# A change to a kernel

A Trainium2 kernel in Tile for eight cores. Each change is traced through the code before it is run; then its result is given, and at the end why.

## The inputs

From the reference program:

~~~python
D_MODEL = 1024
BATCH = 1
SEQ = 1024
DEPTH = 1
CHUNK = 64
N_MEM = 256
HEAD_DIM = 64
D_MIX = D_MODEL
FOX_HEADS = D_MIX // 2 // HEAD_DIM
CHK_HEADS = D_MIX // 2 // HEAD_DIM
D_FOX = FOX_HEADS * HEAD_DIM
D_CHK = CHK_HEADS * HEAD_DIM
LEFT_CHUNKS = 8
BAND = (LEFT_CHUNKS + 1) * CHUNK
MAX_REL = 128
N_REL = 2 * MAX_REL + 1
Q_BLOCK = 128
MEM_HEADS = 4
MEM_HEAD_DIM = D_MODEL // MEM_HEADS
D_FF = 4 * D_MODEL
EPS = 1e-6
D_IN = 3 * D_FOX + FOX_HEADS + 3 * D_CHK
kernel_name = 'hybrid_fox_chunkrel_memxattn_block'
_drawn_inputs = setup_float32
def setup_float32(seed: int = 0) -> dict:
    key = jax.random.key(0)
    ks = jax.random.split(key, 24)
    f32 = jnp.float32
    def w(k, shape, fan_in):
        return jax.random.normal(k, shape, f32) * fan_in ** -0.5
    def gain(k, n):
        return 1.0 + 0.05 * jax.random.normal(k, (DEPTH, n), f32)
    return {
        'x': jax.random.normal(ks[0], (BATCH, SEQ, D_MODEL), f32),
        'mem': jax.random.normal(ks[1], (BATCH, N_MEM, D_MODEL), f32),
        'w_in': w(ks[2], (DEPTH, D_MODEL, D_IN), D_MODEL),
        'b_fgt': 3.0 + 0.1 * jax.random.normal(ks[3], (DEPTH, FOX_HEADS), f32),
        'rel_bias': 0.2 * jax.random.normal(ks[4], (DEPTH, CHK_HEADS, N_REL), f32),
        'g_fox_out': gain(ks[5], D_FOX),
        'g_chk_out': gain(ks[6], D_CHK),
        'w_out': w(ks[7], (DEPTH, D_MIX, D_MODEL), D_MIX),
        'g_mix_pre': gain(ks[8], D_MODEL),
        'g_mix_post': gain(ks[9], D_MODEL),
        'g_mem_kv': gain(ks[10], D_MODEL),
        'w_mq': w(ks[11], (DEPTH, D_MODEL, D_MODEL), D_MODEL),
        'w_mk': w(ks[12], (DEPTH, D_MODEL, D_MODEL), D_MODEL),
        'w_mv': w(ks[13], (DEPTH, D_MODEL, D_MODEL), D_MODEL),
        'w_mo': w(ks[14], (DEPTH, D_MODEL, D_MODEL), D_MODEL),
        'g_mem_pre': gain(ks[15], D_MODEL),
        'g_mem_post': gain(ks[16], D_MODEL),
        'w_ff1': w(ks[17], (DEPTH, D_MODEL, D_FF), D_MODEL),
        'w_ff2': w(ks[18], (DEPTH, D_FF, D_MODEL), D_FF),
        'g_ff_pre': gain(ks[19], D_MODEL),
        'g_ff_post': gain(ks[20], D_MODEL),
    }
def setup_float32(seed=0):
    import zlib
    import numpy as np
    out = dict(_drawn_inputs(seed))
    spreads = {}
    factors = {}
    for name, (base, spread) in spreads.items():
        noise = np.random.default_rng([zlib.crc32(name.encode()), seed]).standard_normal(out[name].shape)
        drawn = base * np.exp(spread * noise) if base else spread * noise
        out[name] = __import__('jax').numpy.asarray(drawn.astype(out[name].dtype))
    for name, factor in factors.items():
        out[name] = (out[name] * factor).astype(out[name].dtype)
    return out
def setup_inputs():
    return {k: jnp.asarray(v).astype(jnp.bfloat16) for k, v in setup_float32(0).items()}
~~~

## The kernel

This version passes the check below.

~~~python
import contextlib
import concourse.bass as bass
from concourse import mybir
BF = mybir.dt.bfloat16
F32 = mybir.dt.float32
ACT = mybir.ActivationFunctionType
ALU = mybir.AluOpType
AX = mybir.AxisListType
EPS = 1e-6
NEG = -1e30
GROUPS = [list(range(8))]
def input_shard_spec():
    ab = ("core_a", "core_b")
    full = ("core_a", "core_b", "hbm")
    return {
        "mem": (None, "hbm", None),
        "w_mq": (None, None, ab),
        "w_mk": (None, None, ab),
        "w_mv": (None, None, ab),
        "w_mo": (None, ab, None),
        "rel_bias": (None, full, None),
        "b_fgt": (None, full),
    }
def kernel(tc, ins, outs):
    nc = tc.nc
    V, S, PE, G, SP = nc.vector, nc.scalar, nc.tensor, nc.gpsimd, nc.sync
    x = ins["x"][0]
    w_in = ins["w_in"][0].rearrange("(t p) c -> p t c", p=128)
    out = outs[0][0]
    S.preload_act_table_set("natural_log_exp_and_others")
    stack = contextlib.ExitStack()
    ET = mybir.EngineType
    with stack:
        stack.enter_context(tc.manual_schedule())
        pool = lambda name, bufs=1, **kw: stack.enter_context(tc.tile_pool(name=name, bufs=bufs, **kw))
        cst = pool("cst")
        big = pool("big")
        psl = pool("psl", bufs=8, space=bass.MemoryType.PSUM)
        K = 1024
        O_AB, O_E, O_WO, O_W1, O_T = 0, 32 * K, 68 * K, 84 * K, 148 * K
        def at(off, shape, dt, name):
            return big.tile(shape, dt, name=name, offset=off)
        def c(shape, dt, name):
            return cst.tile(shape, dt, name=name)
        def pl_():
            return psl.tile([128, 512], F32, name="pl")
        def plt():
            return psl.tile([128, 1024], BF, name="plt", tag="pl")
        def dep(a, b, why):
            tc.add_manual_dep(a.ins, b.ins.name,
                              mybir.DependencyInfo(mybir.DependencyClass.Sync, mybir.DependencyReason.DATA), reason=why)
        xs = [at(O_AB + 16 * K + 2 * K * i, [128, 1024], BF, "xt%d" % i) for i in range(8)]
        xT = at(O_AB, [128, 8, 1024], BF, "xT")
        for i in range(8):
            SP.dma_start(out=xs[i][:], in_=x[i * 128:(i + 1) * 128, :])
        gr = c([40, 128], BF, "gr")
        S.dma_start(out=gr[0:8, :], in_=ins["g_mix_pre"][0].rearrange("(t p) -> t p", p=128))
        trow = c([1, 257], BF, "trow")
        S.dma_start(out=trow[:], in_=ins["rel_bias"][0])
        pid = SP.partition_id()
        W = at(O_E, [128, 8, 386], BF, "W")
        for g in (0, 1, 2):
            SP.dma_start(out=W[:, :, g * 128:g * 128 + 64], in_=w_in[:, :, bass.ds(pid * 64 + g * 512, 64)])
            SP.dma_start(out=W[:, :, g * 128 + 64:g * 128 + 128], in_=w_in[:, :, bass.ds(pid * 64 + 1544 + g * 512, 64)])
            if g == 2:
                SP.dma_start(out=W[:, :, 384:385], in_=w_in[:, :, bass.ds(pid + 1536, 1)], allow_slow_non_contiguous=True)
        brow = c([128, 1], BF, "brow")
        SP.dma_start(out=brow[:], in_=ins["b_fgt"][0].partition_broadcast(128))
        epsc = c([128, 1], F32, "epsc")
        V.memset(epsc[:], EPS)
        ident = c([128, 128], BF, "ident")
        J = c([128, 128], BF, "J")
        Mf = c([128, 128], BF, "Mf")
        H4 = c([128, 128], BF, "H4")
        tri = c([128, 128], F32, "tri")
        ones = c([128, 128], F32, "ones")
        onec = c([128, 1], BF, "onec")
        o8 = c([128, 8], F32, "o8")
        ex = c([128, 9], F32, "ex")
        text = c([1, 400], BF, "text")
        gc = c([128, 8], F32, "gc")
        gc2 = c([128, 24], F32, "gc2")
        t256 = c([1, 1], F32, "t256")
        Hk = c([128, 256], BF, "Hk")
        ssq = c([128, 8], F32, "ssq")
        rs = c([128, 8], F32, "rs")
        dg = [c([128, 128], BF, "dg%d" % i) for i in range(4)]
        tdr = nc.dram_tensor("tdr", [1, 400], BF)
        o = O_T
        fqT = at(o, [128, 1024], BF, "fqT"); o += 2 * K
        fkT = at(o, [128, 1024], BF, "fkT"); o += 2 * K
        cqT = at(o, [128, 1024], BF, "cqT"); o += 2 * K
        ckT = at(o, [128, 1024], BF, "ckT"); o += 2 * K
        va = at(o, [128, 8, 4, 64], BF, "va"); o += 4 * K
        zk = at(o, [128, 8, 67], BF, "zk"); o += 1152
        junkv = at(o, [128, 1024], BF, "junkv")
        o_ys = o; o += 2 * K
        rcs = [at(o + 2 * K * k, [128, 512], F32, "rc%d" % k) for k in range(2)]; o += 4 * K
        pts = [at(o + K * k, [128, 512], BF, "pt%d" % k) for k in range(6)]; o += 6 * K
        yf = at(o, [128, 12, 128], BF, "yf"); o += 3 * K
        yc = at(o, [128, 12, 128], BF, "yc"); o += 3 * K
        pc = at(o, [128, 1024], F32, "pc"); o += 4 * K
        junka = at(o, [128, 1024], BF, "junka"); o += 2 * K
        G.memset(ident[:], 0.0)
        G.affine_select(out=ident[:], in_=ident[:], pattern=[[-1, 128]], compare_op=ALU.not_equal, fill=1.0, base=0, channel_multiplier=1)
        V.memset(text[:], 0.0)
        G.memset(J[:], 0.0)
        G.affine_select(out=J[:], in_=J[:], pattern=[[1, 128]], compare_op=ALU.not_equal, fill=1.0, base=-127, channel_multiplier=1)
        G.memset(Mf[:], 0.0)
        G.affine_select(out=Mf[:], in_=Mf[:], pattern=[[1, 128]], compare_op=ALU.is_ge, fill=NEG, base=-127, channel_multiplier=1)
        G.memset(H4[:], 0.0)
        G.memset(H4[64:128, 64:128], NEG)
        G.memset(tri[:], 1.0)
        G.affine_select(out=tri[:], in_=tri[:], pattern=[[1, 128]], compare_op=ALU.is_ge, fill=0.0, base=0, channel_multiplier=-1)
        G.memset(ckT[64:65, :], -1.0)
        G.memset(cqT[64:65, :], 0.0)
        def rsq(o_, i_, eps, scale=1.0):
            S.activation(out=o_, in_=i_, func=ACT.Ln, bias=eps, scale=scale)
            S.activation(out=o_, in_=o_, func=ACT.Exp, scale=-0.5)
        def sumsq(i):
            if i % 2 == 0 or i == 7:
                S.activation(out=junka[:], in_=xs[i][:], func=ACT.Square, scale=1.0 / 32, accum_out=ssq[:, i:i + 1])
            else:
                V.scalar_tensor_tensor(out=junkv[:], in0=xs[i][:], scalar=1.0 / 1024, in1=xs[i][:],
                                       op0=ALU.mult, op1=ALU.mult, accum_out=ssq[:, i:i + 1])
        def rsx(i):
            rsq(rs[:, i:i + 2], ssq[:, i:i + 2], epsc[:])
        def xpose(i):
            V.tensor_scalar(out=dg[i % 4][:], in0=ident[:], scalar1=rs[:, i:i + 1], scalar2=None, op0=ALU.mult)
            for h in range(2):
                tp = pl_()
                for d in range(4):
                    PE.matmul(tp[:, d * 128:(d + 1) * 128], lhsT=xs[i][:, (h * 4 + d) * 128:(h * 4 + d + 1) * 128], rhs=dg[i % 4][:], start=True, stop=True)
                tps[i, h] = tp
        tps = {}
        def xevac(i):
            for h in range(2):
                (S.copy if h else V.tensor_copy)(out=xT[:, h * 4:h * 4 + 4, i * 128:(i + 1) * 128], in_=tps[i, h][:].rearrange("p (t s) -> p t s", t=4))
        gps = plt()
        PE.transpose(gps[:, 0:8], gr[0:8, :], ident[0:8, 0:8])
        sumsq(0); sumsq(1)
        V.tensor_copy(t256[:], trow[0:1, 256:257])
        V.tensor_scalar(out=text[0:1, 0:257], in0=trow[:], scalar1=t256[:], scalar2=None, op0=ALU.subtract)
        V.tensor_copy(gc[:], gps[:, 0:8])
        G.dma_start(out=tdr[:, :], in_=text[:])
        rsx(0)
        sumsq(2); sumsq(3)
        xpose(0); xpose(1)
        rsx(2)
        xevac(0); xevac(1)
        sumsq(4); sumsq(5)
        xpose(2); xpose(3)
        rsx(4)
        xevac(2); xevac(3)
        sumsq(6); sumsq(7)
        xpose(4); xpose(5)
        rsx(6)
        xevac(4); xevac(5)
        xpose(6); xpose(7)
        xevac(6); xevac(7)
        G.dma_start(out=Hk[:], in_=bass.AP(tdr, 1, [[1, 128], [1, 256]]))
        gb = gc[:].unsqueeze(2)
        for g in range(3):
            w_ = 129 if g == 2 else 128
            G.tensor_tensor(out=W[:, :, g * 128:g * 128 + w_], in0=W[:, :, g * 128:g * 128 + w_], in1=gb.to_broadcast([128, 8, w_]), op=ALU.mult)
            if g == 0:
                G.memset(Hk[0:64, 0:64], NEG)
        G.memset(o8[:], 1.0)
        G.memset(ex[:], 0.0)
        G.memset(va[:, :, 1::2, :], 1.0)
        G.memset(ones[:], 1.0)
        G.memset(zk[:], 0.0)
        G.memset(fkT[64:96, :], 0.0)
        G.memset(fqT[64:96, :], 1.0)
        G.memset(fqT[96:97, :], 0.0)
        G.memset(fkT[96:97, :], -1.0)
        G.memset(onec[:], 1.0)
        gr2 = c([40, 128], BF, "gr2")
        for k, nm in enumerate(["g_mem_kv", "g_mem_pre"]):
            SP.dma_start(out=gr2[k * 8:(k + 1) * 8, :], in_=ins[nm][0].rearrange("(t p) -> t p", p=128))
        for m, nm in enumerate(["g_fox_out", "g_chk_out"]):
            SP.dma_start(out=gr2[16 + 4 * m:20 + 4 * m, :].rearrange("s (a p) -> s a p", a=2),
                         in_=ins[nm][0].rearrange("(a s p) -> s a p", a=2, s=4))
        o = O_E + 6400
        memt = at(o, [128, 1024], BF, "memt"); o += 2 * K
        wmk = at(o, [128, 8, 256], BF, "wmk"); o += 4 * K
        wmv = at(o, [128, 8, 256], BF, "wmv"); o += 4 * K
        wmq = at(o, [128, 8, 256], BF, "wmq"); o += 4 * K
        wmo = at(o, [128, 2, 1024], BF, "wmo"); o += 4 * K
        mT = at(o, [128, 8, 128], BF, "mT"); o += 2 * K
        kT = at(o, [128, 2, 128], BF, "kT"); o += 512
        vT = at(o, [128, 2, 128], BF, "vT"); o += 512
        wqT = at(o, [128, 2, 1024], BF, "wqT"); o += 4 * K
        assert o <= O_E + 32 * K
        ab = at(O_E + 32 * K, [128, 2048], BF, "ab")
        SP.dma_start(out=memt[:], in_=ins["mem"][0])
        for t_, nm in ((wmk, "w_mk"), (wmq, "w_mq"), (wmv, "w_mv"), (wmo, "w_mo")):
            SP.dma_start(out=t_[:], in_=ins[nm][0].rearrange("(t p) c -> p t c", p=128))
        wo = at(O_WO, [128, 8, 1024], BF, "wo")
        wsrc = ins["w_out"][0]
        for m in range(2):
            for a in range(2):
                SP.dma_start(out=wo[a * 64:(a + 1) * 64, m * 4:(m + 1) * 4, :],
                                           in_=wsrc[m * 512 + a * 256:m * 512 + (a + 1) * 256, :].rearrange("(s p) n -> p s n", p=64))
        xo = c([128, 1024], BF, "xo")
        SP.dma_start(out=xo[:], in_=x[bass.ds(pid * 128, 128), :])
        grow = {}
        for nm in ("g_mix_post", "g_mem_post", "g_ff_pre", "g_ff_post"):
            t_ = c([128, 1024], BF, "b" + nm)
            SP.dma_start(out=t_[:], in_=ins[nm][0].partition_broadcast(128))
            grow[nm] = t_
        ffl = []
        ffo = [O_W1 + 8 * K * k for k in range(8)] + [O_E + 8 * K * k for k in range(4)] + [O_WO, O_WO + 8 * K, O_AB, O_AB + 8 * K]
        def ffload(k, after=None):
            t_ = at(ffo[k], [128, 4096], BF, "ff%d" % k)
            if k < 8:
                d = SP.dma_start(out=t_[:].rearrange("p (t n) -> p t n", t=8),
                                 in_=ins["w_ff1"][0].rearrange("(t p) n -> p t n", p=128)[:, :, k * 512:(k + 1) * 512])
            else:
                kk = k - 8
                d = SP.dma_start(out=t_[:].rearrange("p (a n) -> p a n", a=4),
                                 in_=ins["w_ff2"][0][kk * 512:(kk + 1) * 512, :].rearrange("(a p) n -> p a n", p=128))
            if len(ffl) >= 2:
                dep(d, ffl[-2][1], "pace")
            if after is not None:
                dep(d, after, "hold")
            ffl.append((t_, d))
        fl = c([128, 8], F32, "fl")
        def vproj(j0):
            ps = pl_()
            for k in range(2):
                j = j0 + k
                for t in range(8):
                    PE.matmul(ps[:, k * 256:k * 256 + 129], lhsT=xT[:, t, j * 128:(j + 1) * 128], rhs=W[:, t, 256:385],
                              start=(t == 0), stop=(t == 7))
            pv = ps[:].rearrange("p (k c) -> p k c", k=2)
            S.copy(out=fl[:, j0:j0 + 2], in_=pv[:, :, 128])
            S.copy(out=va[:, j0:j0 + 2, 0::2, :], in_=pv[:, :, 0:128].rearrange("p k (a c) -> p k a c", a=2))
        def qkproj(g, h):
            cols = slice(h * 512, (h + 1) * 512)
            ps = pl_()
            for t in range(8):
                PE.matmul(ps[:], lhsT=W[:, t, g * 128:(g + 1) * 128], rhs=xT[:, t, cols], start=(t == 0), stop=(t == 7))
            if g == 0:
                V.tensor_scalar(out=cqT[0:64, cols], in0=ps[64:128, :], scalar1=0.125, scalar2=None, op0=ALU.mult)
                V.tensor_scalar(out=fqT[0:64, cols], in0=ps[0:64, :], scalar1=0.125, scalar2=None, op0=ALU.mult)
            else:
                S.copy(out=ckT[0:64, cols], in_=ps[64:128, :])
                S.copy(out=fkT[0:64, cols], in_=ps[0:64, :])
        bcol = c([128, 1], F32, "bcol")
        fb = c([128, 8], F32, "fb")
        fe = c([128, 8], F32, "fe")
        lf = c([128, 8], F32, "lf")
        nc8 = c([128, 8], F32, "nc8")
        def gate1():
            V.tensor_copy(bcol[:], brow[:])
            V.tensor_scalar(out=fb[:], in0=fl[:], scalar1=bcol[:], scalar2=None, op0=ALU.add)
            V.scalar_tensor_tensor(out=fe[:], in0=fb[:], scalar=-1.0, in1=fb[:], op0=ALU.mult, op1=ALU.max)
            S.activation(out=fe[:], in_=fe[:], func=ACT.Exp, scale=-1.0)
            S.activation(out=fe[:], in_=fe[:], func=ACT.Ln, bias=1.0)
        def gate2():
            V.scalar_tensor_tensor(out=lf[:], in0=fb[:], scalar=0.0, in1=fe[:], op0=ALU.min, op1=ALU.subtract)
            V.tensor_tensor_scan(out=ex[:, 1:9], data0=o8[:], data1=lf[:], initial=0.0, op0=ALU.mult, op1=ALU.add)
        def gate3():
            cps = pl_()
            PE.matmul(cps[:, 0:8], lhsT=tri[:], rhs=lf[:], start=True, stop=False)
            PE.matmul(cps[:, 0:8], lhsT=ones[:], rhs=ex[:, 0:8], start=False, stop=True)
            V.tensor_scalar(out=nc8[:], in0=cps[:, 0:8], scalar1=-1.0, scalar2=None, op0=ALU.mult)
            V.tensor_copy(zk[:, :, 64], nc8[:])
            V.tensor_tensor(out=nc8[:], in0=nc8[:], in1=zk[:, :, 64], op=ALU.subtract)
            V.tensor_copy(zk[:, :, 65], nc8[:])
            V.tensor_tensor(out=zk[:, :, 66], in0=nc8[:], in1=zk[:, :, 65], op=ALU.subtract)
        def gate4():
            for h in range(2):
                ps = pl_()
                for k in range(4):
                    PE.matmul(ps[0:67, k * 128:(k + 1) * 128], lhsT=zk[:, 4 * h + k, :], rhs=ident[:], start=True, stop=True)
                S.copy(out=fkT[64:67, h * 512:(h + 1) * 512], in_=ps[64:67, :])
        mxf = c([128, 8], BF, "mxf")
        mxc = c([128, 8], BF, "mxc")
        mx2 = c([128, 16, 2], BF, "mx2")
        def rowmax(mx, t, base, n, qt, kt, kk, extra):
            cuts = [(0, n)] if n <= 512 else [(0, n - 512), (n - 512, n)]
            for i, (c0, c1) in enumerate(cuts):
                ps = pl_()
                ex_ = [e for e in extra if c0 <= e[0] < c1]
                PE.matmul(ps[:, 0:c1 - c0], lhsT=qt[0:kk, t * 128:(t + 1) * 128], rhs=kt[0:kk, base + c0:base + c1], start=True, stop=not ex_)
                for q, e in enumerate(ex_):
                    PE.matmul(ps[:, e[0] - c0:e[0] - c0 + 128], lhsT=e[1], rhs=J[:], start=False, stop=(q == len(ex_) - 1))
                dst = mx[:, t:t + 1] if len(cuts) == 1 else mx2[:, t + (8 if mx is mxc else 0), i:i + 1]
                V.reduce_max(out=dst, in_=ps[:, 0:c1 - c0], axis=AX.X)
            if t == 7:
                a = 12 if mx is mxc else 4
                V.reduce_max(out=mx[:, 4:8], in_=mx2[:, a:a + 4, :], axis=AX.X)
        def fmax(t):
            n = (t + 1) * 128
            rowmax(mxf, t, 0, n, fqT, fkT, 97, [(n - 128, Mf[:])])
        def cmax(t):
            lo = max(0, t - 4)
            n = (t + 1 - lo) * 128
            extra = [(n - 128, Hk[:, 0:128])]
            if t >= 1:
                extra.append((n - 256, Hk[:, 128:256]))
            if t >= 4:
                extra.append((0, H4[:]))
            rowmax(mxc, t, lo * 128, n, cqT, ckT, 65, extra)
        def mrow(mx, dst, row, g):
            ps = pl_()
            for k in range(4):
                t = 4 * g + k
                PE.matmul(ps[:, k * 128:(k + 1) * 128], lhsT=mx[:, t:t + 1].to_broadcast([128, 128]), rhs=ident[:], start=True, stop=True)
            S.copy(out=dst[row:row + 1, g * 512:(g + 1) * 512], in_=ps[row:row + 1, :])
        DIAG = [[(0, 0, 512, 0)], [(1, 128, 512, 0), (3, 384, 512, 384)], [(2, 256, 512, 0)]]
        FSL = {0: DIAG, 1: [[(j, 0, 512, 0)] for j in range(4)] + [[(j + 4, a, b, p) for (j, a, b, p) in s_] for s_ in DIAG]}
        CSL = {0: DIAG, 1: [[(3, 0, 512, 0)], [(4, 0, 512, 0)], [(2, 0, 384, 0), (0, 0, 128, 384)],
                            [(5, 128, 512, 0), (7, 384, 512, 384)], [(1, 0, 256, 0), (6, 256, 512, 256)]]}
        npt = [0]
        accs = {}
        queue = []
        def slot(kind, g, n):
            sl = (CSL if kind == "c" else FSL)[g]
            q0 = g * 512
            ps = pl_()
            tot = 0
            for (j, a, b, p) in sl[n]:
                adds = []
                for t in range(4 * g + a // 128, 4 * g + b // 128):
                    m = None
                    if kind == "f":
                        if t == j:
                            m = Mf[:]
                    elif t == j:
                        m = Hk[:, 0:128]
                    elif t == j + 1:
                        m = Hk[:, 128:256]
                    elif t == j + 4:
                        m = H4[:]
                    if m is not None:
                        adds.append((t * 128 - q0 - a + p, m))
                kt, qt, kk = (ckT, cqT, 65) if kind == "c" else (fkT, fqT, 97)
                PE.matmul(ps[:, p:p + b - a], lhsT=kt[0:kk, j * 128:(j + 1) * 128], rhs=qt[0:kk, q0 + a:q0 + b], start=True, stop=not adds)
                for i, (o_, m) in enumerate(adds):
                    PE.matmul(ps[:, o_:o_ + 128], lhsT=J[:], rhs=m, start=False, stop=(i == len(adds) - 1))
                tot = max(tot, p + b - a)
            pt = pts[npt[0] % 6]
            npt[0] += 1
            S.activation(out=pt[:, 0:tot], in_=ps[:, 0:tot], func=ACT.Exp)
            queue.append((kind, g, n, pt))
        def pv():
            kind, g, n, pt = queue.pop(0)
            sl = (CSL if kind == "c" else FSL)[g]
            if n == 0:
                accs[kind, g] = pl_()
            acc = accs[kind, g]
            v0 = 2 if kind == "c" else 0
            for i, (j, a, b, p) in enumerate(sl[n]):
                PE.matmul(acc[:, a:b], lhsT=va[:, j, v0:v0 + 2, :].rearrange("p a c -> p (a c)"), rhs=pt[:, p:p + b - a],
                          start=(n == 0 and i == 0), stop=(n == len(sl) - 1 and i == len(sl[n]) - 1))
            if n == len(sl) - 1:
                rc = rcs[g]
                p0 = 64 if kind == "c" else 0
                S.activation(out=rc[0:64, :], in_=acc[64:128, :], func=ACT.Ln)
                S.activation(out=rc[0:64, :], in_=rc[0:64, :], func=ACT.Exp, scale=-1.0)
                return V.tensor_tensor(out=ys[p0:p0 + 64, g * 512:(g + 1) * 512], in0=acc[0:64, :], in1=rc[0:64, :], op=ALU.mult)
        def mem0():
            mss = c([128, 1], F32, "mss")
            S.activation(out=junka[:], in_=memt[:], func=ACT.Square, scale=1.0 / 32, accum_out=mss[:])
            rsq(mss[:], mss[:], epsc[:])
            V.tensor_scalar(out=dg[0][:], in0=ident[:], scalar1=mss[:], scalar2=None, op0=ALU.mult)
        def mem1():
            gps = plt()
            PE.transpose(gps[:, 0:24], gr2[0:24, :], ident[0:24, 0:24])
            V.tensor_copy(gc2[:], gps[:, 0:24])
            for h in range(2):
                tp = pl_()
                for d in range(4):
                    dd_ = h * 4 + d
                    PE.matmul(tp[:, d * 128:(d + 1) * 128], lhsT=memt[:, dd_ * 128:(dd_ + 1) * 128], rhs=dg[0][:], start=True, stop=True)
                V.tensor_tensor(out=mT[:, h * 4:h * 4 + 4, :], in0=tp[:].rearrange("p (t s) -> p t s", t=4),
                                in1=gc2[:, h * 4:h * 4 + 4].unsqueeze(2).to_broadcast([128, 4, 128]), op=ALU.mult)
        def memkv(wt, dst):
            ps = pl_()
            for e in range(2):
                for t in range(8):
                    PE.matmul(ps[:, e * 128:(e + 1) * 128], lhsT=wt[:, t, e * 128:(e + 1) * 128], rhs=mT[:, t, :], start=(t == 0), stop=(t == 7))
            S.copy(out=dst[:].rearrange("p a b -> p (a b)"), in_=ps[:, 0:256])
        def memq(e):
            tp = plt()
            for d in range(8):
                PE.transpose(tp[:, d * 128:(d + 1) * 128], wmq[:, d, e * 128:(e + 1) * 128], ident[:])
            (S.copy if e else V.tensor_copy)(out=wqT[:, e, :], in_=tp[:])
        def memA(h):
            ps = pl_()
            for d in range(4):
                for e in range(2):
                    dd_ = h * 4 + d
                    PE.matmul(ps[:, d * 128:(d + 1) * 128], lhsT=wqT[:, e, dd_ * 128:(dd_ + 1) * 128], rhs=kT[:, e, :], start=(e == 0), stop=(e == 1))
            V.scalar_tensor_tensor(out=ab[:, h * 512:(h + 1) * 512].rearrange("p (t m) -> p t m", t=4), in0=ps[:].rearrange("p (t m) -> p t m", t=4), scalar=1.0 / 16,
                                   in1=gc2[:, 8 + h * 4:12 + h * 4].unsqueeze(2).to_broadcast([128, 4, 128]), op0=ALU.mult, op1=ALU.mult)
        def memB(hf):
            ps = pl_()
            for e in range(2):
                PE.matmul(ps[:], lhsT=vT[:, e, :], rhs=wmo[:, e, hf * 512:(hf + 1) * 512], start=(e == 0), stop=(e == 1))
            S.copy(out=ab[:, 1024 + hf * 512:1024 + (hf + 1) * 512], in_=ps[:])
        ys = at(o_ys, [128, 1024], BF, "ys")
        AB = at(O_AB, [128, 8, 2048], BF, "AB")
        def wofold(r):
            G.tensor_tensor(out=wo[:, r, :], in0=wo[:, r, :], in1=gc2[:, 16 + r:17 + r].to_broadcast([128, 1024]), op=ALU.mult)
        def a2a(p0, dst, sem):
            n = 0
            for b in range(2):
                n += cc.remote_dma_broadcast_einops(dst[b * 64:(b + 1) * 64, 4 - 4 * b:12 - 4 * b, :], ys[p0:p0 + 64, :], remote_sem=sem, rearrange="R p (S f) -> S p R f")
            return n
        qkproj(0, 0)
        qkproj(1, 0)
        qkproj(0, 1)
        cmax(0); cmax(1)
        qkproj(1, 1)
        cmax(2); cmax(3)
        mem0()
        vproj(0)
        vproj(2)
        mrow(mxc, cqT, 64, 0)
        vproj(4)
        slot("c", 0, 0)
        cmax(4)
        vproj(6)
        slot("c", 0, 1)
        mem1()
        gate1()
        cmax(5)
        slot("c", 0, 2)
        pv()
        memkv(wmk, kT)
        pv()
        gate2()
        cmax(6)
        memq(0)
        pv()
        gate3()
        cmax(7)
        memq(1)
        memkv(wmv, vT)
        mrow(mxc, cqT, 64, 1)
        memA(0); memA(1)
        gate4()
        memB(0); memB(1)
        coll = contextlib.ExitStack()
        cc = coll.enter_context(tc.collective(replica_groups=GROUPS, shared_outs=[AB[:], yf[:], yc[:]], sems=3))
        nAB = cc.remote_dma_broadcast_einops(AB[:], ab[:], remote_sem=cc.sems[0], repeat="R p f -> S p R f")
        slot("c", 1, 0)
        fmax(0); fmax(1)
        slot("c", 1, 1)
        pv()
        fmax(2)
        slot("c", 1, 2)
        pv()
        fmax(3)
        slot("c", 1, 3)
        pv()
        fmax(4)
        mrow(mxf, fqT, 96, 0)
        slot("c", 1, 4)
        ffload(0)
        pv()
        fmax(5)
        pv()
        for r in (4, 5, 6, 7):
            wofold(r)
        nC = a2a(64, yc, cc.sems[1])
        for r in range(4):
            wofold(r)
        slot("f", 0, 0)
        fmax(6)
        slot("f", 0, 1)
        pv()
        fmax(7)
        slot("f", 0, 2)
        pv()
        mrow(mxf, fqT, 96, 1)
        pv()
        slot("f", 1, 0)
        slot("f", 1, 1)
        slot("f", 1, 2)
        for n in range(3, 7):
            pv()
            slot("f", 1, n)
        pv()
        pv()
        pv()
        nF = a2a(0, yf, cc.sems[2])
        cc.wait_inc(cc.sems[0], nAB, acquire=[AB[:]])
        cc.wait_inc(cc.sems[1], nC, acquire=[yc[:]])
        cc.wait_inc(cc.sems[2], nF, acquire=[yf[:]])
        coll.close()
        o = O_T
        x1 = at(o, [128, 1024], F32, "x1"); o += 4 * K
        tt = at(o, [128, 1024], F32, "tt"); o += 4 * K
        tg = at(o, [128, 1024], BF, "tg"); o += 2 * K
        x1b = at(o, [128, 1024], BF, "x1b"); o += 2 * K
        o = O_T + 12 * K + 1152 + 2 * K
        o_rl = o
        pm = at(o, [128, 1024], BF, "pm"); o += 2 * K
        pmT = at(o, [128, 8, 128], BF, "pmT"); o += 2 * K
        tg2 = at(o, [128, 1024], BF, "tg2"); o += 2 * K
        x1T = at(o, [128, 8, 128], BF, "x1T"); o += 2 * K
        ob = at(o, [128, 1024], BF, "ob"); o += 2 * K
        sqf = c([128, 4, 128], BF, "sqf")
        sqc = c([128, 4, 128], BF, "sqc")
        H = [slice(0, 512), slice(512, 1024)]
        def sidesq(y, sq, m):
            S.activation(out=sq[:], in_=y[:, 4:8, :], func=ACT.Square)
            p2 = pl_()
            for s_ in range(4):
                PE.matmul(p2[:, 0:1], lhsT=sq[:, s_, :], rhs=onec[:], start=(s_ == 0), stop=(s_ == 3))
            rr = c([128, 1], F32, "rmix%d" % m)
            rsq(rr[:], p2[:, 0:1], epsc[:], scale=1.0 / 512)
            return rr
        def side(y, m, hf):
            po = pl_()
            for s_ in range(4):
                last = PE.matmul(po[:], lhsT=y[:, 4 + s_, :], rhs=wo[:, m * 4 + s_, H[hf]], start=(s_ == 0), stop=(s_ == 3))
            return po, last
        rc_ = sidesq(yc, sqc, 1)
        for hf in range(2):
            pcs, _ = side(yc, 1, hf)
            (V.tensor_scalar(out=pc[:, H[hf]], in0=pcs[:], scalar1=rc_[:], scalar2=None, op0=ALU.mult) if hf == 0 else
             S.activation(out=pc[:, H[hf]], in_=pcs[:], func=ACT.Copy, scale=rc_[:]))
        pf = [None, None]
        pf[0], fop = side(yf, 0, 0)
        rf = sidesq(yf, sqf, 0)
        pf[1], _ = side(yf, 0, 1)
        fops = [fop]
        for k in range(1, 12):
            ffload(k, after=fops[0] if k == 1 else None)
        dd = c([128, 128], BF, "dd")
        def norm(st, eps, name):
            ste = c([128, 1], F32, name + "e")
            V.tensor_tensor(out=ste[:], in0=st[:, 0:1], in1=eps, op=ALU.add)
            rr = c([128, 1], F32, name)
            S.activation(out=rr[:], in_=st[:, 1:2], func=ACT.Ln, bias=ste[:])
            S.activation(out=rr[:], in_=rr[:], func=ACT.Exp, scale=-0.5)
            return rr
        def xpre(resb):
            tp = [pl_(), pl_()]
            for d in range(8):
                PE.matmul(tp[d // 4][:, (d % 4) * 128:(d % 4 + 1) * 128], lhsT=resb[:, d * 128:(d + 1) * 128], rhs=ident[:], start=(d % 4 == 0), stop=False)
            return tp
        def xposed(tp, tgt, rr, dst):
            S.activation(out=dd[:], in_=ident[:], func=ACT.Copy, scale=rr[:])
            for d in range(8):
                PE.matmul(tp[d // 4][:, (d % 4) * 128:(d % 4 + 1) * 128], lhsT=tgt[:, d * 128:(d + 1) * 128], rhs=dd[:], start=False, stop=(d % 4 == 3))
            V.tensor_copy(dst[:, 0:4, :], tp[0][:].rearrange("p (t s) -> p t s", t=4))
            S.copy(out=dst[:, 4:8, :], in_=tp[1][:].rearrange("p (t s) -> p t s", t=4))
        st1 = c([128, 2], F32, "st1")
        for hf in range(2):
            V.scalar_tensor_tensor(out=tt[:, H[hf]], in0=pf[hf][:], scalar=rf[:], in1=pc[:, H[hf]], op0=ALU.mult, op1=ALU.add)
            S.activation(out=junka[:, H[hf]], in_=tt[:, H[hf]], func=ACT.Square, scale=1.0 / 32, accum_out=st1[:, hf:hf + 1])
            V.tensor_tensor(out=tg[:, H[hf]], in0=tt[:, H[hf]], in1=grow["g_mix_post"][:, H[hf]], op=ALU.mult)
        tp1 = xpre(xo)
        rr1 = norm(st1, epsc[:], "rr1")
        xposed(tp1, tg, rr1, x1T)
        V.scalar_tensor_tensor(out=x1[:], in0=tg[:], scalar=rr1[:], in1=xo[:], op0=ALU.mult, op1=ALU.add)
        m1 = c([128, 1], F32, "m1")
        S.activation(out=junka[:], in_=x1[:], func=ACT.Square, scale=1.0 / 32, accum_out=m1[:])
        r1 = c([128, 1], F32, "r1")
        rsq(r1[:], m1[:], epsc[:])
        G.tensor_tensor(out=x1b[:], in0=x1[:], in1=grow["g_ff_pre"][:], op=ALU.mult)
        g2f = c([128, 1024], BF, "g2f")
        G.tensor_tensor(out=g2f[:], in0=grow["g_mem_post"][:], in1=grow["g_ff_pre"][:], op=ALU.mult)
        mx = c([128, 4], F32, "mx")
        den = c([128, 4], F32, "den")
        dh = [c([128, 128], BF, "dh%d" % h) for h in range(4)]
        pmo = []
        def mlog(h):
            pl = pl_()
            for d in range(8):
                PE.matmul(pl[:, 0:256], lhsT=x1T[:, d, :], rhs=AB[:, h * 2:(h + 1) * 2, d * 128:(d + 1) * 128], start=(d == 0), stop=(d == 7))
            V.reduce_max(out=mx[:, h:h + 1], in_=pl[:, 0:256], axis=AX.X)
            V.tensor_scalar(out=mx[:, h:h + 1], in0=mx[:, h:h + 1], scalar1=r1[:], scalar2=-1.0, op0=ALU.mult, op1=ALU.mult)
            S.activation(out=pm[:, h * 256:(h + 1) * 256], in_=pl[:, 0:256], func=ACT.Exp, scale=r1[:], bias=mx[:, h:h + 1], accum_out=den[:, h:h + 1])
        def mlog2(h):
            V.reciprocal(out=den[:, h:h + 1], in_=den[:, h:h + 1])
            V.tensor_scalar(out=dh[h][:], in0=ident[:], scalar1=den[:, h:h + 1], scalar2=None, op0=ALU.mult)
        def mpv(h):
            tp = pl_()
            for r in range(2):
                PE.matmul(tp[:, r * 128:(r + 1) * 128], lhsT=pm[:, (2 * h + r) * 128:(2 * h + r + 1) * 128], rhs=dh[h][:], start=True, stop=True)
            S.copy(out=pmT[:, 2 * h:2 * h + 2, :], in_=tp[:, 0:256].rearrange("p (t s) -> p t s", t=2))
            if not pmo:
                pmo.extend([pl_(), pl_()])
            for hf in range(2):
                for r in (2 * h, 2 * h + 1):
                    PE.matmul(pmo[hf][:], lhsT=pmT[:, r, :], rhs=AB[:, r, 1024 + hf * 512:1024 + (hf + 1) * 512], start=(r == 0), stop=(r == 7))
        for h in range(4):
            mlog(h)
            mlog2(h - 1) if h else None
        mpv(0)
        mlog2(3)
        mpv(1)
        mpv(2)
        tp2 = xpre(x1b)
        mpv(3)
        for k in range(12, 16):
            ffload(k)
        x2 = at(O_AB + 16 * K, [128, 1024], F32, "x2")
        x2T = at(O_AB + 20 * K, [128, 8, 128], BF, "x2T")
        aT = at(O_AB + 22 * K, [128, 32, 128], BF, "aT")
        tg3 = at(O_AB + 30 * K, [128, 1024], BF, "tg3")
        st2 = c([128, 2], F32, "st2")
        for hf in range(2):
            S.activation(out=junka[:, H[hf]], in_=pmo[hf][:], func=ACT.Square, scale=1.0 / 32, accum_out=st2[:, hf:hf + 1])
            V.tensor_tensor(out=tg2[:, H[hf]], in0=pmo[hf][:], in1=g2f[:, H[hf]], op=ALU.mult)
        rr2 = norm(st2, epsc[:], "rr2")
        xposed(tp2, tg2, rr2, x2T)
        for hf in range(2):
            V.scalar_tensor_tensor(out=x2[:, H[hf]], in0=pmo[hf][:], scalar=rr2[:], in1=grow["g_mem_post"][:, H[hf]], op0=ALU.mult, op1=ALU.mult)
        G.tensor_tensor(out=x2[:], in0=x2[:], in1=x1[:], op=ALU.add)
        m2 = c([128, 1], F32, "m2")
        S.activation(out=junka[:], in_=x2[:], func=ACT.Square, scale=1.0 / 32, accum_out=m2[:])
        e2 = c([128, 1], F32, "e2")
        V.tensor_scalar(out=e2[:], in0=m2[:], scalar1=EPS, scalar2=None, op0=ALU.add)
        V.tensor_tensor(out=e2[:], in0=e2[:], in1=e2[:], op=ALU.mult)
        V.tensor_scalar(out=e2[:], in0=e2[:], scalar1=EPS, scalar2=None, op0=ALU.mult)
        rls = [at(o_rl + 2 * K * k, [128, 512], F32, "rl%d" % k) for k in range(2)]
        for b in range(8):
            ps = pl_()
            for k in range(4):
                for d in range(8):
                    PE.matmul(ps[:, k * 128:(k + 1) * 128], lhsT=ffl[b][0][:, d * 512 + k * 128:d * 512 + (k + 1) * 128], rhs=x2T[:, d, :], start=(d == 0), stop=(d == 7))
            rl = rls[b % 2]
            S.activation(out=rl[:], in_=ps[:], func=ACT.Relu)
            V.tensor_tensor(out=aT[:, b * 4:(b + 1) * 4, :].rearrange("p a c -> p (a c)"), in0=rl[:], in1=ps[:], op=ALU.mult)
        py = [pl_(), pl_()]
        st3 = c([128, 2], F32, "st3")
        order = [(f, hf) for f in range(24) for hf in range(2)] + [(f, hf) for hf in range(2) for f in range(24, 32)]
        for f, hf in order:
            PE.matmul(py[hf][:], lhsT=aT[:, f, :], rhs=ffl[8 + f // 4][0][:, (f % 4) * 1024 + hf * 512:(f % 4) * 1024 + (hf + 1) * 512],
                      start=(f == 0), stop=(f == 31))
        for hf in range(2):
            S.activation(out=junka[:, H[hf]], in_=py[hf][:], func=ACT.Square, scale=1.0 / 32, accum_out=st3[:, hf:hf + 1])
            V.tensor_tensor(out=tg3[:, H[hf]], in0=py[hf][:], in1=grow["g_ff_post"][:, H[hf]], op=ALU.mult)
        rr3 = norm(st3, e2[:], "rr3")
        V.scalar_tensor_tensor(out=ob[:], in0=tg3[:], scalar=rr3[:], in1=x2[:], op0=ALU.mult, op1=ALU.add)
        oall = at(O_W1, [128, 8, 1024], BF, "oall")
        with tc.collective(replica_groups=GROUPS, shared_outs=[oall[:]], sems=1) as cc:
            n = cc.remote_dma_broadcast_einops(oall[:], ob[:], remote_sem=cc.sems[0], repeat="R p f -> S p R f")
            cc.wait_inc(cc.sems[0], n, acquire=[oall[:]])
        SP.dma_start(out=out.rearrange("(r p) n -> p r n", p=128), in_=oall[:])
~~~

## The check

Each version is built for the chip and then run in the instruction-level simulator with its race detector on. The run must end, and the outputs must be finite and agree with the reference within bounds. A version can fail by a data race, a semaphore race, a deadlock, NaN or inf, wrong values, a read of memory that it has not written, or a refusal by the build. The simulator fills memory that was never written with NaN and refuses most reads of bytes that still belong to an earlier tile. Tile gives a tile its slot at its first write; tiles of one tag take their slots in the order in which the code first writes them, while other ready work may be reordered; a deadlock over slots is found when the kernel is built. The race detector takes semaphore waits and drains, with what follows from them, as order. Queue order serves between TensorE's matmuls and transposes, except in the row-tile case below; on another engine it does not order a compute instruction's write after an earlier compute instruction's read, whatever the distance. It also counts as data races, when nothing orders them, two engines on one PSUM bank and 32-partition quadrant, reads included; two matmuls from different row tiles of one tiling mode into one bank and quadrant; and two Pool instructions in which different Q7 cores both read or both write the same 16 partitions, the cores being counted from each operand's start partition. A wait on an engine's compute instruction covers its earlier compute instructions. Most reads of SBUF or PSUM bytes last written under another tensor's name are refused, padding included.

## Change 1, to the kernel above

~~~diff
--- before.py
+++ after.py
@@ -1,6 +1,7 @@
 import contextlib
 import concourse.bass as bass
 from concourse import mybir
+from concourse.replica_groups import PhysicalAddress, get_dma_mask_from_physical, logical_to_physical_core_id
 BF = mybir.dt.bfloat16
 F32 = mybir.dt.float32
 ACT = mybir.ActivationFunctionType
@@ -84,7 +85,7 @@
         Hk = c([128, 256], BF, "Hk")
         ssq = c([128, 8], F32, "ssq")
         rs = c([128, 8], F32, "rs")
-        dg = [c([128, 128], BF, "dg%d" % i) for i in range(4)]
+        dg = [c([128, 128], BF, "dg%d" % i) for i in range(6)]
         tdr = nc.dram_tensor("tdr", [1, 400], BF)
         o = O_T
         fqT = at(o, [128, 1024], BF, "fqT"); o += 2 * K
@@ -126,11 +127,11 @@
         def rsx(i):
             rsq(rs[:, i:i + 2], ssq[:, i:i + 2], epsc[:])
         def xpose(i):
-            V.tensor_scalar(out=dg[i % 4][:], in0=ident[:], scalar1=rs[:, i:i + 1], scalar2=None, op0=ALU.mult)
+            V.tensor_scalar(out=dg[i % 6][:], in0=ident[:], scalar1=rs[:, i:i + 1], scalar2=None, op0=ALU.mult)
             for h in range(2):
                 tp = pl_()
                 for d in range(4):
-                    PE.matmul(tp[:, d * 128:(d + 1) * 128], lhsT=xs[i][:, (h * 4 + d) * 128:(h * 4 + d + 1) * 128], rhs=dg[i % 4][:], start=True, stop=True)
+                    PE.matmul(tp[:, d * 128:(d + 1) * 128], lhsT=xs[i][:, (h * 4 + d) * 128:(h * 4 + d + 1) * 128], rhs=dg[i % 6][:], start=True, stop=True)
                 tps[i, h] = tp
         tps = {}
         def xevac(i):
@@ -147,24 +148,24 @@
         sumsq(2); sumsq(3)
         xpose(0); xpose(1)
         rsx(2)
+        xpose(2); xpose(3)
+        sumsq(4); sumsq(5)
         xevac(0); xevac(1)
-        sumsq(4); sumsq(5)
-        xpose(2); xpose(3)
+        sumsq(7)
         rsx(4)
+        sumsq(6)
         xevac(2); xevac(3)
-        sumsq(6); sumsq(7)
         xpose(4); xpose(5)
         rsx(6)
-        xevac(4); xevac(5)
+        xevac(4)
         xpose(6); xpose(7)
-        xevac(6); xevac(7)
+        xevac(5); xevac(6); xevac(7)
         G.dma_start(out=Hk[:], in_=bass.AP(tdr, 1, [[1, 128], [1, 256]]))
         gb = gc[:].unsqueeze(2)
         for g in range(3):
             w_ = 129 if g == 2 else 128
             G.tensor_tensor(out=W[:, :, g * 128:g * 128 + w_], in0=W[:, :, g * 128:g * 128 + w_], in1=gb.to_broadcast([128, 8, w_]), op=ALU.mult)
-            if g == 0:
-                G.memset(Hk[0:64, 0:64], NEG)
+        G.memset(Hk[0:64, 0:64], NEG)
         G.memset(o8[:], 1.0)
         G.memset(ex[:], 0.0)
         G.memset(va[:, :, 1::2, :], 1.0)
@@ -175,6 +176,7 @@
         G.memset(fqT[96:97, :], 0.0)
         G.memset(fkT[96:97, :], -1.0)
         G.memset(onec[:], 1.0)
+        g2f = c([128, 1024], BF, "g2f")
         gr2 = c([40, 128], BF, "gr2")
         for k, nm in enumerate(["g_mem_kv", "g_mem_pre"]):
             SP.dma_start(out=gr2[k * 8:(k + 1) * 8, :], in_=ins[nm][0].rearrange("(t p) -> t p", p=128))
@@ -411,6 +413,26 @@
             for b in range(2):
                 n += cc.remote_dma_broadcast_einops(dst[b * 64:(b + 1) * 64, 4 - 4 * b:12 - 4 * b, :], ys[p0:p0 + 64, :], remote_sem=sem, rearrange="R p (S f) -> S p R f")
             return n
+        sqf = c([128, 4, 128], BF, "sqf")
+        sqc = c([128, 4, 128], BF, "sqc")
+        H = [slice(0, 512), slice(512, 1024)]
+        def sidesq(y, sq, m):
+            S.activation(out=sq[:], in_=y[:, 4:8, :], func=ACT.Square)
+            p2 = pl_()
+            for s_ in range(4):
+                PE.matmul(p2[:, 0:1], lhsT=sq[:, s_, :], rhs=onec[:], start=(s_ == 0), stop=(s_ == 3))
+            rr = c([128, 1], F32, "rmix%d" % m)
+            rsq(rr[:], p2[:, 0:1], epsc[:], scale=1.0 / 512)
+            return rr
+        def side(y, m, hf):
+            po = pl_()
+            for s_ in range(4):
+                last = PE.matmul(po[:], lhsT=y[:, 4 + s_, :], rhs=wo[:, m * 4 + s_, H[hf]], start=(s_ == 0), stop=(s_ == 3))
+            return po, last
+        def warm(n, src, w=512):
+            ps = pl_()
+            for _ in range(n):
+                PE.matmul(ps[:, 0:w], lhsT=ident[:], rhs=src, start=True, stop=True)
         qkproj(0, 0)
         qkproj(1, 0)
         qkproj(0, 1)
@@ -470,6 +492,7 @@
         nC = a2a(64, yc, cc.sems[1])
         for r in range(4):
             wofold(r)
+        G.tensor_tensor(out=g2f[:], in0=grow["g_mem_post"][:], in1=grow["g_ff_pre"][:], op=ALU.mult)
         slot("f", 0, 0)
         fmax(6)
         slot("f", 0, 1)
@@ -479,6 +502,8 @@
         pv()
         mrow(mxf, fqT, 96, 1)
         pv()
+        cc.wait_inc(cc.sems[0], nAB, acquire=[AB[:]])
+        cc.wait_inc(cc.sems[1], nC, acquire=[yc[:]])
         slot("f", 1, 0)
         slot("f", 1, 1)
         slot("f", 1, 2)
@@ -486,11 +511,13 @@
             pv()
             slot("f", 1, n)
         pv()
-        pv()
-        pv()
+        rc_ = sidesq(yc, sqc, 1)
+        pcs = [side(yc, 1, hf)[0] for hf in range(2)]
+        pv()
+        V.tensor_scalar(out=pc[:, H[0]], in0=pcs[0][:], scalar1=rc_[:], scalar2=None, op0=ALU.mult)
+        fin = pv()
+        S.activation(out=pc[:, H[1]], in_=pcs[1][:], func=ACT.Copy, scale=rc_[:])
         nF = a2a(0, yf, cc.sems[2])
-        cc.wait_inc(cc.sems[0], nAB, acquire=[AB[:]])
-        cc.wait_inc(cc.sems[1], nC, acquire=[yc[:]])
         cc.wait_inc(cc.sems[2], nF, acquire=[yf[:]])
         coll.close()
         o = O_T
@@ -505,38 +532,22 @@
         tg2 = at(o, [128, 1024], BF, "tg2"); o += 2 * K
         x1T = at(o, [128, 8, 128], BF, "x1T"); o += 2 * K
         ob = at(o, [128, 1024], BF, "ob"); o += 2 * K
-        sqf = c([128, 4, 128], BF, "sqf")
-        sqc = c([128, 4, 128], BF, "sqc")
-        H = [slice(0, 512), slice(512, 1024)]
-        def sidesq(y, sq, m):
-            S.activation(out=sq[:], in_=y[:, 4:8, :], func=ACT.Square)
-            p2 = pl_()
-            for s_ in range(4):
-                PE.matmul(p2[:, 0:1], lhsT=sq[:, s_, :], rhs=onec[:], start=(s_ == 0), stop=(s_ == 3))
-            rr = c([128, 1], F32, "rmix%d" % m)
-            rsq(rr[:], p2[:, 0:1], epsc[:], scale=1.0 / 512)
-            return rr
-        def side(y, m, hf):
-            po = pl_()
-            for s_ in range(4):
-                last = PE.matmul(po[:], lhsT=y[:, 4 + s_, :], rhs=wo[:, m * 4 + s_, H[hf]], start=(s_ == 0), stop=(s_ == 3))
-            return po, last
-        rc_ = sidesq(yc, sqc, 1)
+        warm(5, wo[:, 0, 0:512])
+        rf = sidesq(yf, sqf, 0)
+        pf = []
         for hf in range(2):
-            pcs, _ = side(yc, 1, hf)
-            (V.tensor_scalar(out=pc[:, H[hf]], in0=pcs[:], scalar1=rc_[:], scalar2=None, op0=ALU.mult) if hf == 0 else
-             S.activation(out=pc[:, H[hf]], in_=pcs[:], func=ACT.Copy, scale=rc_[:]))
-        pf = [None, None]
-        pf[0], fop = side(yf, 0, 0)
-        rf = sidesq(yf, sqf, 0)
-        pf[1], _ = side(yf, 0, 1)
-        fops = [fop]
+            p_, fop = side(yf, 0, hf)
+            pf.append(p_)
+            if hf == 0:
+                fops = [fop]
         for k in range(1, 12):
             ffload(k, after=fops[0] if k == 1 else None)
         dd = c([128, 128], BF, "dd")
-        def norm(st, eps, name):
+        def norm0(st, eps, name):
             ste = c([128, 1], F32, name + "e")
             V.tensor_tensor(out=ste[:], in0=st[:, 0:1], in1=eps, op=ALU.add)
+            return ste
+        def norm1(st, ste, name):
             rr = c([128, 1], F32, name)
             S.activation(out=rr[:], in_=st[:, 1:2], func=ACT.Ln, bias=ste[:])
             S.activation(out=rr[:], in_=rr[:], func=ACT.Exp, scale=-0.5)
@@ -556,18 +567,19 @@
         for hf in range(2):
             V.scalar_tensor_tensor(out=tt[:, H[hf]], in0=pf[hf][:], scalar=rf[:], in1=pc[:, H[hf]], op0=ALU.mult, op1=ALU.add)
             S.activation(out=junka[:, H[hf]], in_=tt[:, H[hf]], func=ACT.Square, scale=1.0 / 32, accum_out=st1[:, hf:hf + 1])
+        tp1 = xpre(xo)
+        warm(3, wo[:, 0, 0:512])
+        ste = norm0(st1, epsc[:], "rr1")
+        for hf in range(2):
             V.tensor_tensor(out=tg[:, H[hf]], in0=tt[:, H[hf]], in1=grow["g_mix_post"][:, H[hf]], op=ALU.mult)
-        tp1 = xpre(xo)
-        rr1 = norm(st1, epsc[:], "rr1")
+        rr1 = norm1(st1, ste, "rr1")
         xposed(tp1, tg, rr1, x1T)
-        V.scalar_tensor_tensor(out=x1[:], in0=tg[:], scalar=rr1[:], in1=xo[:], op0=ALU.mult, op1=ALU.add)
-        m1 = c([128, 1], F32, "m1")
-        S.activation(out=junka[:], in_=x1[:], func=ACT.Square, scale=1.0 / 32, accum_out=m1[:])
-        r1 = c([128, 1], F32, "r1")
-        rsq(r1[:], m1[:], epsc[:])
+        m1 = c([128, 2], F32, "m1")
+        for hf in range(2):
+            V.scalar_tensor_tensor(out=x1[:, H[hf]], in0=tg[:, H[hf]], scalar=rr1[:], in1=xo[:, H[hf]], op0=ALU.mult, op1=ALU.add)
+            S.activation(out=junka[:, H[hf]], in_=x1[:, H[hf]], func=ACT.Square, scale=1.0 / 32, accum_out=m1[:, hf:hf + 1])
+        r1 = norm1(m1, norm0(m1, epsc[:], "r1"), "r1")
         G.tensor_tensor(out=x1b[:], in0=x1[:], in1=grow["g_ff_pre"][:], op=ALU.mult)
-        g2f = c([128, 1024], BF, "g2f")
-        G.tensor_tensor(out=g2f[:], in0=grow["g_mem_post"][:], in1=grow["g_ff_pre"][:], op=ALU.mult)
         mx = c([128, 4], F32, "mx")
         den = c([128, 4], F32, "den")
         dh = [c([128, 128], BF, "dh%d" % h) for h in range(4)]
@@ -594,7 +606,8 @@
                     PE.matmul(pmo[hf][:], lhsT=pmT[:, r, :], rhs=AB[:, r, 1024 + hf * 512:1024 + (hf + 1) * 512], start=(r == 0), stop=(r == 7))
         for h in range(4):
             mlog(h)
-            mlog2(h - 1) if h else None
+            if h:
+                mlog2(h - 1)
         mpv(0)
         mlog2(3)
         mpv(1)
@@ -611,7 +624,10 @@
         for hf in range(2):
             S.activation(out=junka[:, H[hf]], in_=pmo[hf][:], func=ACT.Square, scale=1.0 / 32, accum_out=st2[:, hf:hf + 1])
             V.tensor_tensor(out=tg2[:, H[hf]], in0=pmo[hf][:], in1=g2f[:, H[hf]], op=ALU.mult)
-        rr2 = norm(st2, epsc[:], "rr2")
+            if hf == 0:
+                ste = norm0(st2, epsc[:], "rr2")
+        warm(3, x1b[:, 0:512])
+        rr2 = norm1(st2, ste, "rr2")
         xposed(tp2, tg2, rr2, x2T)
         for hf in range(2):
             V.scalar_tensor_tensor(out=x2[:, H[hf]], in0=pmo[hf][:], scalar=rr2[:], in1=grow["g_mem_post"][:, H[hf]], op0=ALU.mult, op1=ALU.mult)
@@ -633,17 +649,34 @@
             V.tensor_tensor(out=aT[:, b * 4:(b + 1) * 4, :].rearrange("p a c -> p (a c)"), in0=rl[:], in1=ps[:], op=ALU.mult)
         py = [pl_(), pl_()]
         st3 = c([128, 2], F32, "st3")
-        order = [(f, hf) for f in range(24) for hf in range(2)] + [(f, hf) for hf in range(2) for f in range(24, 32)]
-        for f, hf in order:
-            PE.matmul(py[hf][:], lhsT=aT[:, f, :], rhs=ffl[8 + f // 4][0][:, (f % 4) * 1024 + hf * 512:(f % 4) * 1024 + (hf + 1) * 512],
-                      start=(f == 0), stop=(f == 31))
+        oall = at(O_W1, [128, 8, 1024], BF, "oall")
+        G.memset(oall[:], 0.0)
+        with tc.collective(replica_groups=GROUPS, shared_outs=[oall[:]], sems=2) as cc:
+            order = [(f, hf) for f in range(24) for hf in range(2)] + [(f, hf) for hf in range(2) for f in range(24, 32)]
+            for f, hf in order:
+                PE.matmul(py[hf][:], lhsT=aT[:, f, :], rhs=ffl[8 + f // 4][0][:, (f % 4) * 1024 + hf * 512:(f % 4) * 1024 + (hf + 1) * 512],
+                          start=(f == 0), stop=(f == 31))
+            for hf in range(2):
+                S.activation(out=junka[:, H[hf]], in_=py[hf][:], func=ACT.Square, scale=1.0 / 32, accum_out=st3[:, hf:hf + 1])
+                V.tensor_tensor(out=tg3[:, H[hf]], in0=py[hf][:], in1=grow["g_ff_post"][:, H[hf]], op=ALU.mult)
+                if hf == 0:
+                    ste = norm0(st3, e2[:], "rr3")
+            rr3 = norm1(st3, ste, "rr3")
+            for hf in range(2):
+                V.scalar_tensor_tensor(out=ob[:, H[hf]], in0=tg3[:, H[hf]], scalar=rr3[:], in1=x2[:, H[hf]], op0=ALU.mult, op1=ALU.add)
+            for arm in tc.SwitchCoreId([ET.Pool], n=256):
+                rank = arm.logical % 8
+                if rank == 0:
+                    cc.wait_entry_barrier(synchronizes=[oall[:]])
+                    for hf in range(2):
+                        cc.wait_inc(cc.sems[hf], 80, acquire=[oall[:, :, H[hf]]])
+                else:
+                    root = logical_to_physical_core_id(arm.logical - rank, arm.node_id_4)
+                    pa_ = PhysicalAddress.from_phys(root, node_id=arm.node_id_4)
+                    for hf in range(2):
+                        cc.remote_dma(oall[:, rank, H[hf]], ob[:, H[hf]], remote_sem=cc.sems[hf], pid=pa_.pnc, routing_id=pa_.rid,
+                                      dma_engine_mask=get_dma_mask_from_physical(arm.pa.phys, root))
+        rows = out.rearrange("(r p) n -> p r n", p=128)
+        SP.dma_start(out=rows[:, 0, :], in_=ob[:])
         for hf in range(2):
-            S.activation(out=junka[:, H[hf]], in_=py[hf][:], func=ACT.Square, scale=1.0 / 32, accum_out=st3[:, hf:hf + 1])
-            V.tensor_tensor(out=tg3[:, H[hf]], in0=py[hf][:], in1=grow["g_ff_post"][:, H[hf]], op=ALU.mult)
-        rr3 = norm(st3, e2[:], "rr3")
-        V.scalar_tensor_tensor(out=ob[:], in0=tg3[:], scalar=rr3[:], in1=x2[:], op0=ALU.mult, op1=ALU.add)
-        oall = at(O_W1, [128, 8, 1024], BF, "oall")
-        with tc.collective(replica_groups=GROUPS, shared_outs=[oall[:]], sems=1) as cc:
-            n = cc.remote_dma_broadcast_einops(oall[:], ob[:], remote_sem=cc.sems[0], repeat="R p f -> S p R f")
-            cc.wait_inc(cc.sems[0], n, acquire=[oall[:]])
-        SP.dma_start(out=out.rearrange("(r p) n -> p r n", p=128), in_=oall[:])
+            SP.dma_start(out=rows[:, 1:8, H[hf]], in_=oall[:, 1:8, H[hf]])
~~~

### Trace

1. The diff, in order:
   - An import of routing helpers.
   - `dg` grows from 4 to 6 tiles of 256 bytes, indexed `i % 6`.
   - The prologue is reordered: `xpose(2); xpose(3)` move ahead of `xevac(0)`, and `sumsq(7)` ahead of `sumsq(6)`. This touches `psl` slots, `ssq` and `rs`.
   - The `Hk` memset moves behind the three `W` scalings.
   - `g2f` is allocated early and computed on Pool after `wofold`.
   - `sqf`, `sqc`, `sidesq` and `side` move up, and `warm` is new.
   - The waits on `cc.sems[0]` and `cc.sems[1]` move before `slot("f", 1, 0)`. The `yc` projection moves between the last `pv()` calls.
   - `norm` is split into `norm0` and `norm1`, and `m1` becomes [128,2].
   - The final broadcast becomes a gather to rank 0 with two semaphores, a memset of `oall` and split stores.

2. Prologue slots, taking the 8 `psl` slots in strict rotation. `gps` takes slot 0, and `xpose(0)` to `xpose(2)` take 1-6. `xpose(3)` takes 7 and then 0 again. Does slot 0 free up? `V.tensor_copy(gc[:], gps[:, 0:8])` is emitted earlier, so it does. `xpose(4)` takes 1,2 after `xevac(0)`, and `xpose(5)` takes 3,4 after `xevac(1)`. `xpose(6)` takes 5,6 and `xpose(7)` takes 7,0, after `xevac(2); xevac(3)`. Every release depends only on instructions emitted earlier, so there is no cycle. Tile 5 is evacuated later, but its slots 3,4 are not requested before that.

3. Prologue data. `rsx(4)` reads `ssq[:, 4:6]`, and both columns are written by `sumsq(4); sumsq(5)` before it. `rsx(6)` reads columns 6:8; `sumsq(7)` and `sumsq(6)` both precede it. `xpose(2)` follows `rsx(2)`. `dg[0]` is rewritten at i=6 and `dg[1]` at i=7; their readers are the tracked matmuls of i=0 and 1. `mem0` writes `dg[0]` again after all of that. All values are unchanged.

4. `Hk`: the load comes first, then the `W` multiplies, then `G.memset(Hk[0:64, 0:64], NEG)`. The first reader is `cmax(0)`, later in the code. It closes.

5. Space, since the kernel is near the limit. `big` ends at 148·1024 + 36·1024 + 1152 = 189568 bytes. The Trainium skill leaves about 208 KiB = 212992, so `cst` has 23424. With 32-byte padding, `cst` from `gr` to `gr2` holds 6368 (the six `dg` being 1536). `xo` and `grow` add 10240, giving 16608. `fl`, the gate, `mx*` and `mss` tiles add 352 (16960). `sqf`, `sqc` and `rmix` add 2112 (19072). `dd` and `st1` add 288, `rr1`, `rr1e` 64, `m1`, `r1`, `r1e` 96 (19520). `g2f` adds 2048, `mx`, `den` 64, `dh` 1024 (22656). The `st2`, `rr2`, `m2`, `e2`, `st3`, `rr3` group adds 256, giving 22912. It fits with 512 bytes to spare, tight but inside; any further reserve is not printed.

6. Early waits. Could `cc.wait_inc(cc.sems[0], ...)` before the last fox slots block peers? The `AB` send is issued right after the collective opens, and `nC = a2a(64, ...)` before these waits, on every core. Neither needs anything issued after the waits. Only `a2a(0, yf, ...)` comes behind them. No circular wait arises. `sidesq(yc, ...)` reads `yc` after its acquire, and `side(yc, 1, hf)` reads `wo` after `wofold`; `wofold` rows 4-7 serve m=1.

7. PSUM there. `FSL[1]` has 7 slots: four `pv()` in the loop, then one, then two (`fin` the last), so 7. The accumulator `accs["f",1]` is allocated at the first `pv()`. After it come slots 3,4,5,6, then `p2`, `pcs[0]` and `pcs[1]`: seven tiles. The eighth is the one in `warm(5, ...)`, emitted after the last read of the accumulator. Even strict rotation does not deadlock.

8. `pc` is at O_T+30K+1152. The late tiles end at O_T+24K+1152 (`ob`), so nothing overlays it between its writes and the `tt` read. `pcs[0]` is read by V and `pcs[1]` by S, in separate banks.

9. `warm` writes a PSUM tile that no instruction reads; each matmul is `start=True, stop=True`, bf16, 512 columns, one bank. Sources: `wo[:, 0, 0:512]` is folded already and is replaced only by `ffload(12)`, emitted later. `x1b` is written by Pool before the third `warm`. With `pmo` live, the later allocations are two `tp`, the `tp2` pair, one `tp`, and the `warm` tile: six. The seventh, in the feed-forward loop, follows the last `pmo` reads.

10. `norm0` adds epsilon to `st[:, 0:1]`, and `norm1` takes Ln of `st[:, 1:2]` plus that. The sum of both halves plus epsilon is the old quantity. `m1` halves carry scale 1/32 each, so the sum is the mean square as before. New names `r1e` and `r1` do not clash: the old `r1` tile was removed. `norm0(st3, e2[:], ...)` follows `e2`. `g2f` is written from loaded `grow` rows long before `tg2`.

11. `oall` is 16 KiB at O_W1, over `ff0` and `ff1`. Their last readers are blocks b=0,1 of the first feed-forward product, emitted before `G.memset(oall[:], 0.0)`. The memset takes the bytes under the new name, so non-root cores later store written bytes. It precedes the collective; can remote rows land before root's memset? `shared_outs=[oall[:]]` ties the entry to it. What `cc.remote_dma` waits on internally is not printed.

12. The count: is 80 right for seven senders? The Trainium skill describes an ordinary DMA as raising its semaphore by 16, which would give 112, and 80 would then be an early wait. Here each transfer carries `dma_engine_mask=get_dma_mask_from_physical(...)`, so its increment may follow the mask. The skill's two dies of four cores give three same-die and four cross-die senders: 3·16 + 4·8 = 80 fits exactly. The mask body is not printed, so this remains the main open point, not a proven fault.

13. The stores. Each core writes row block 0 from `ob`, and blocks 1-7 from `oall`. On rank 0 that is the whole result: sender `rank` writes `oall[:, rank, H[hf]]`, and each half is acquired on its own semaphore. On the other ranks block 0 gets that rank's rows and the rest zeros, so the result is right only if the output is taken from rank 0. Printed lines do not say which core is compared. The arm conditions and the zero fill point to a design that delivers on rank 0. Reads of `ob` by the stores and by the remote DMA are both reads.

14. Weighing: reorderings, slots, space and norm splits close. The riskiest access is the store of `oall[:, 1:8, H[hf]]`, closed by `cc.wait_inc(cc.sems[hf], 80, acquire=[oall[:, :, H[hf]]])` if the masks sum to 80. A smaller risk is non-root output being compared. No failure follows from the printed lines; the forecast is a pass.

Verdict before the run: it passes the check (chance of passing: 70 in 100).

### Result

The version passed the check.

## Why change 1 passed

A near version read memory that it had not written, or went out of bounds:

~~~text
concourse.bass_interp.WorkerFailure: Worker process crashed during simulation: 5 (exit code 1)
Worker 5 raised RuntimeError: Attempt to read data for sbuf tensor oall_1479 (id: 145) accessed memory that's potentially conflicting with
- ff0_803 (line 43, id: 93)
- ff1_971 (line 43, id: 105)
~~~

From that version to this one:

~~~diff
--- before.py
+++ after.py
@@ -651,4 +651,5 @@
         st3 = c([128, 2], F32, "st3")
         oall = at(O_W1, [128, 8, 1024], BF, "oall")
+        G.memset(oall[:], 0.0)
         with tc.collective(replica_groups=GROUPS, shared_outs=[oall[:]], sems=2) as cc:
             order = [(f, hf) for f in range(24) for hf in range(2)] + [(f, hf) for hf in range(2) for f in range(24, 32)]
~~~

The easiest place to break is the last store. `SP.dma_start(out=rows[:, 1:8, H[hf]], in_=oall[:, 1:8, H[hf]])` stands outside the `SwitchCoreId` arms, so every core reads rows 1-7 of `oall`. Only rank 0 receives those rows: the other arms send `ob` to `root` and write nothing into their own `oall`.

`oall` lies at `O_W1`, 16 KiB over the 8 KiB tiles `ff0` and `ff1`. In the near version the run stopped in worker 5 because a read of `oall_1479` met bytes still held by `ff0_803` and `ff1_971`. The message names no instruction, but this store is the only local read of `oall` printed, and its blocks 1-7 span both tiles that the message lists.

`G.memset(oall[:], 0.0)` is the only line that differs. It gives all of `oall` a local write under its own name on every core, after feed-forward blocks b=0 and b=1 have read `ff0` and `ff1`. The check's rule that bytes last written under another tensor's name are refused decides the case.

On rank 0, each half is acquired with a count of 80. `wait_inc` declares that count and holds later accesses of `oall`. The run passed with it.

On a chip. No chip run of this version is shown, and a pass in the simulator leaves that open.

The trace in hindsight. The forecast was right. Step 11 decided it: the memset "takes the bytes under the new name", so the other cores store written bytes. Step 14 is false where it says the store is "closed by `cc.wait_inc(cc.sems[hf], 80, ...)`": the near version keeps that line and still failed in worker 5, so on the senders it is the memset that closes it. Other numbers recount, including 22912 of 23424 bytes in step 5.

The result settles the open doubts of steps 11 to 13 for this check: root's memset and the arriving rows are accepted as ordered, 80 is accepted, and zero rows on other ranks are not faulted. The split 3·16 + 4·8 in step 12 was a guess at an unprinted mask; the pass does not show it.

To carry over. When a broadcast becomes a gather to one core but every core still reads the gathered tile, check that each non-receiving core writes those bytes locally under that tile's name, above all where the tile overlays an earlier one.
